# A change to a kernel

A Trainium2 kernel in raw Bass. Each change is traced through the code before it is run; then its result is given, and at the end why.

## The inputs

From the reference program:

~~~python
D_MODEL = 1024
BATCH = 1
SEQ = 2048
DEPTH = 1
EXPAND = 2
D_MIX = EXPAND * D_MODEL
D_CONV = D_MIX // 2
D_GMLP = D_MIX - D_CONV
CONV_GROUPS = 8
CONV_GROUP_DIM = D_CONV // CONV_GROUPS
GMLP_HEADS = 8
GMLP_HEAD_DIM = D_GMLP // GMLP_HEADS
CONV_WIDTH = 31
CONV_HALF = CONV_WIDTH // 2
CHUNK = 128
EPS = 1e-6
D_IN = 3 * D_CONV + 3 * D_GMLP
SPLITS = (D_CONV, 2 * D_CONV, 3 * D_CONV, 3 * D_CONV + D_GMLP, 3 * D_CONV + 2 * D_GMLP)
_first_inputs = first_inputs
_narrow_inputs = first_inputs
D_MIX_2 = D_MODEL
HYENA_WIDTH = D_MIX_2 // 2
POOL_WIDTH = D_MIX_2 - HYENA_WIDTH
HYENA_ORDER = 2
N_DIRECTIONS = 2
SHORT_CONV = 3
FILTER_EMB = 33
FILTER_BANDS = (FILTER_EMB - 1) // 2
FILTER_HIDDEN = 64
FAST_DECAY_PCT = 0.3
SLOW_DECAY_PCT = 1.5
DECAY_TARGET = 1e-2
POOL_WINDOWS = (2, 4, 8, 16)
POOL_GROUP = POOL_WIDTH // len(POOL_WINDOWS)
HYENA_IN = (HYENA_ORDER + 1) * HYENA_WIDTH
PROJ_WIDTH = HYENA_IN + HYENA_WIDTH + 2 * POOL_WIDTH
GRID_W = 64
ATT_HEADS = 8
def setup_inputs(seed=0):
    out = dict(first_inputs(seed))
    for name, value in second_inputs(seed + 1).items():
        if name != "x":
            out[name + "_2"] = value
    for name, value in third_inputs(seed + 2).items():
        if name != "x":
            out[name + "_3"] = value
    return out
def setup_inputs(seed=0):
    import zlib
    import numpy as np
    out = dict(_drawn_inputs(seed))
    spreads = {}
    factors = {'b_out_3': 8.0}
    for name, (base, spread) in spreads.items():
        noise = np.random.default_rng([zlib.crc32(name.encode()), seed]).standard_normal(out[name].shape)
        drawn = base * np.exp(spread * noise) if base else spread * noise
        out[name] = __import__('jax').numpy.asarray(drawn.astype(out[name].dtype))
    for name, factor in factors.items():
        out[name] = (out[name] * factor).astype(out[name].dtype)
    return out
~~~

## The kernel

This version passes the check below. Parts that the changes do not touch are left out, as marked.

~~~python
import math
from contextlib import ExitStack
import numpy as np
import concourse.bass as bass
from concourse import mybir
F32 = mybir.dt.float32
F32R = mybir.dt.float32r
ACT = mybir.ActivationFunctionType
ALU = mybir.AluOpType
AXX = mybir.AxisListType.X
S_LEN = 2048
D = 1024
EPS = 1e-6
TWO_PI = 2 * math.pi
# ... lines 15 to 17 left out
class Sig:
    def __init__(self, c, sem, step, n):
        self.c, self.sem, self.step, self.n, self.at = c, sem, step, n, {}
    def up(self, ev):
        self.n[0] += self.step
        if self.c.counting:
            assert ev not in self.at, ev
            self.at[ev] = self.n[0]
        assert self.at[ev] == self.n[0], ev
        return self.sem, self.step
# ... lines 28 to 31 left out
    def end(self):
        return self.sem, max(self.at.values(), default=0)
class Count:
    def wait_ge(self, sem, value):
        return self
    def then_inc(self, sem, value):
        return self
# ... lines 39 to 47 left out
        self.bank, self.before = {}, {}
# ... lines 49 to 53 left out
        self.before[key] = self.held.get(b)
# ... lines 55 to 59 left out
def make_context(nc, ctx, A):
# ... lines 61 to 70 left out
    def dsig(name, on=None):
        return sig(name, on, 16)
    c.sig, c.dsig = sig, dsig
    c.NF = 52688
    c.pair = ctx.enter_context(nc.sbuf_tensor("pair", [128, 2, 128], mybir.dt.int32))
# ... lines 76 to 85 left out
    def view(name, off, *dims, r=False):
        n = 1
        for d in dims:
            n *= d
        assert off + n <= c.NF, (name, off, dims)
        v = nc.alloc_sbuf_tensor_at(name, [128, n], F32R if r else F32, offset=base + 4 * off, align_bytes=4)[:, :]
        if len(dims) == 2:
            return v.rearrange("p (a b) -> p a b", b=dims[1])
        if len(dims) == 3:
            return v.rearrange("p (a b c) -> p a b c", b=dims[1], c=dims[2])
        return v
    c.view = view
# ... lines 98 to 103 left out
    c.R0 = 1330
# ... lines 105 to 110 left out
    c.Y = nc.dram_tensor("y_tiles", (16, 128, S_LEN), F32, kind="Internal").ap()
    c.GD = nc.dram_tensor("g_tiles", (24, 128, S_LEN), F32, kind="Internal").ap()
    c.const_ld, c.const_ms = dsig("const_ld"), sig("const_ms")
    c.by_act, c.by_dve = sig("bank_read_by_act"), sig("bank_read_by_dve")
# ... lines 115 to 120 left out
    c.row_ld = [dsig(f"row_ld{i}") for i in range(8)]
# ... lines 122 to 124 left out
def take_bank(e, c, key, banks=None):
    banks = banks or c.banks
    p = banks.take(key)
    before = banks.before[key]
    if before is not None:
        e.wait_ge(*emptied(c, before))
    return p
# ... lines 132 to 137 left out
        self.raw = c.view(f"wraw_{blk}", off, 2, 1024)
# ... lines 139 to 150 left out
        dram, col = self.tiles[n]
# ... lines 152 to 175 left out
        tb, j = i // 4, (i % 4) * 128
# ... lines 177 to 184 left out
def out_half(e, c, p, KT, yh, yl, WO, h, before=None):
    for k in range(KT):
        if before is not None:
            before(k)
        wh, wl = WO[:, k, h * 512:(h + 1) * 512], WO[:, k, 1024 + h * 512:1024 + (h + 1) * 512]
        e.matmul(p[:, :], yh(k), wh, start=k == 0, stop=False)
        e.matmul(p[:, :], yh(k), wl, start=False, stop=False)
        t = e.matmul(p[:, :], yl(k), wh, start=False, stop=k == KT - 1)
    return t
# ... lines 194 to 260 left out
    L = S_LEN
# ... lines 262 to 268 left out
    tb = np.stack([2048 - n - 32 * i for n in range(32)])
# ... lines 270 to 286 left out
def window_constants():
# ... lines 288 to 297 left out
    pair = np.stack([same & (s <= t), same & (s >= t)]).astype(np.int32)
# ... lines 299 to 317 left out
    def col(name):
        t, a, n = cols[name]
        return c.pcol[:, t, a:a + n]
# ... lines 321 to 323 left out
    c.cols, c.col, c.convw = cols, col, convw
def b1_layout(c):
    L = c.b1 = K()
    R0, R2, view, take = c.R0, c.R2, c.view, c.take
    param_cols(c)
    L.ss, L.rstd = view("b1_ss", take(16), 16), view("b1_rstd", take(16), 16)
    L.ms, L.cs = view("b1_ms", take(16), 16), view("b1_cs", take(8), 8)
    L.rows = [view(f"b1_x{i}", R0 + 3 * 8192 + i * 1024, 1024) for i in range(8)] + \
             [view(f"b1_x{8 + i}", R2 + 10240 + i * 1024, 1024) for i in range(8)]
    L.wa = view("w_ada", R0, 6, 8, 512)
# ... lines 334 to 336 left out
    L.W = Stream(c, 1, R2, 4, tiles, lambda n: 2 if n > 40 and n % 2 else 1)
    L.srow = view("ada_row", R2 + 2048, 2048)
    L.grow, L.brow = view("gate_row_sb", R2 + 4096, 1024), view("gate_bias", R2 + 5120, 1024)
    L.tmp = view("ht_tmp", R2 + 6144, 4, 512)
    L.junk = view("b1_junk", R2 + 6144, 1024)
    L.praw = view("par_raw", R2 + 8192, 4, 128)
    o = R2 + 10240
    L.AP = [view("conv_in0", o, 2080), view("conv_in1", o + 2080, 2080)]
    L.CV = view("conv_acc", o + 4160, 2048)
    L.sgt = view("b1_sig", o + 6208, 2, 512)
    L.ost = view("b1_ost", o + 7232, 2, 512)
    L.bst = view("v_stats", take(384), 16, 24)
    L.mv, L.rs = view("v_mv", take(32), 16, 2), view("v_rs", take(16), 16)
    L.s2 = view("x1_ss", take(32), 2, 16)
    L.WO = view("wo1", R0, 16, 2048, r=True)
    L.woraw = view("wo1_raw", R2 + 12288, 4, 1024)
    L.LD = view("o1_ld", R2, 4, 1024)
    L.fg, L.gate = view("final_g", R2 + 4096, 1024), view("gate_b", R2 + 5120, 1024)
    L.BT, L.wsT = view("sg_bias", R2 + 6144, 8, 128), view("w_s_t", R2 + 7168, 8, 128)
    p = [R2 + 8192, R2 + 12288]
    L.yh = [view(f"o1_yh{q}", p[q], 2, 1024, r=True) for q in range(2)]
    L.yl = [view(f"o1_yl{q}", p[q] + 2048, 2, 1024, r=True) for q in range(2)]
    L.sq = [view(f"o1_sq{q}", p[q] + 1024, 1024) for q in range(2)]
    L.red = [view(f"o1_red{q}", p[q] + 3072, 256) for q in range(2)]
    L.mu = [view(f"o1_mu{q}", p[q] + 3328, 128) for q in range(2)]
    L.rsd = [view(f"o1_rsd{q}", p[q] + 3456, 128) for q in range(2)]
    L.X, L.T = view("o1_x", R2 + 16384, 1024), view("o1_t", R2 + 17408, 1024)
    L.GR = c.nc.dram_tensor("gate_row", (1024,), F32, kind="Internal").ap()
    L.VR = c.nc.dram_tensor("v_rows", (S_LEN, D), F32, kind="Internal").ap()
    L.slots, n = [], 0
    for ch in range(8):
        L.slots += [("w", n), ("w", n + 1)]
        for tb in range(4):
# ... lines 370 to 374 left out
        for tb in range(4):
# ... lines 376 to 381 left out
    L.conv, jobs = {}, []
    for at, s in enumerate(L.slots):
        many = {"glu": 4, "a": 4, "gate": 4, "bg": 2, "u": 2, "v": 6, "conv": 62}.get(s[0], 0)
        L.conv[at], jobs = jobs[:many], jobs[many:]
        if s[0] == "conv":
            jobs = [(s[1], h, j) for h in range(2) for j in range(31)]
    L.conv_rest = jobs
    L.ostr, L.sgr, L.sg_user = {}, {}, {}
# ... lines 390 to 397 left out
    L.ost_at = {n: s for s, n in L.ostr.items()}
    sig, dsig = c.sig, c.dsig
    L.par_zero, L.par_ld, L.par_tr = sig("par_zero"), dsig("par_ld"), sig("par_turned")
    L.x_ld = [dsig(f"x_ld{q}") for q in range(4)]
    L.ost_out = [dsig(f"b1_out{q}", L.x_ld[q]) for q in range(2)]
    L.wa_ld = [dsig(f"w_ada_ld{q}") for q in range(2)]
    L.brow_ld = dsig("gate_bias_ld")
    L.stat, L.scaled = sig("b1_row_stats"), sig("b1_rows_scaled")
    L.ada, L.ms_done = sig("ada_done"), sig("ada_shift_scale")
    L.gate_st = dsig("gate_row_st")
    L.pads = sig("conv_pads")
    L.conv_step = sig("conv_step")
    L.cv_out = [dsig(f"conv_out{h}") for h in range(2)]
    L.bn = sig("v_stats_done")
    L.wo_ld = [dsig(f"wo_ld{r}") for r in range(4)]
    L.wo_hi, L.wo_lo_dve, L.wo_lo_pool = sig("wo_hi"), sig("wo_lo_dve"), sig("wo_lo_pool")
    c.wo_ld, c.wo_hi, c.wo_lo_dve, c.wo_lo_pool = L.wo_ld, L.wo_hi, L.wo_lo_dve, L.wo_lo_pool
    L.mv_done, L.o_ld, L.c_ld = sig("v_mean_var"), [dsig(f"o1_ld{q}") for q in range(4)], dsig("o1_const_ld")
    L.o_act, L.o_dve, L.o_pool, L.o_pe = sig("o1_act"), sig("o1_dve"), sig("o1_pool"), sig("o1_pe")
    L.xin, L.x1_st = dsig("o1_x_ld"), dsig("x1_st")
def b1_sp(e, c):
    L, A = c.b1, c.A
# ... lines 420 to 453 left out
    L = c.b1
# ... lines 455 to 458 left out
    L = c.b1
# ... lines 460 to 481 left out
    L = c.b1
# ... lines 483 to 485 left out
    L, A, col = c.b1, c.A, c.col
# ... lines 487 to 504 left out
        e.activation(L.junk, L.rows[i], ACT.Square, accum_out=L.ss[:, i:i + 1]).then_inc(*L.stat.up(("sq", i)))
# ... lines 506 to 510 left out
    for tb in range(4):
# ... lines 512 to 532 left out
        elif s[0] in ("glu", "bg"):
# ... lines 534 to 541 left out
        elif s[0] in ("gate", "v"):
# ... lines 543 to 568 left out
def b1_ost_free(e, c, r):
    L = c.b1
    if r >= 2:
        e.wait_ge(*L.ost_out[r % 2][1, r - 2])
        before = L.ost_at[r - 2]
# ... lines 574 to 576 left out
    L = c.b1
# ... lines 578 to 580 left out
    L, A = c.b1, c.A
# ... lines 582 to 629 left out
        e.activation(L.T, L.X, ACT.Square, accum_out=s).then_inc(*L.o_act.up(("xsq", i)))
# ... lines 631 to 634 left out
        e.activation(L.T, L.X, ACT.Square, accum_out=L.s2[:, 1, i:i + 1]).then_inc(*L.o_act.up(("x1sq", i)))
# ... lines 636 to 638 left out
    L, col = c.b1, c.col
# ... lines 640 to 655 left out
    for tb in range(4):
# ... lines 657 to 718 left out
    L = c.b1
# ... lines 720 to 722 left out
    L = c.b1
# ... lines 724 to 760 left out
        e.scalar_tensor_tensor(rsd, p[:, 128:256], 1.0 / D, rsd, ALU.mult, ALU.subtract).then_inc(*c.by_dve.up(("st", i)))
# ... lines 762 to 799 left out
    L = c.b1
    for tb in range(4):
# ... lines 802 to 835 left out
def b1_pe(e, c):
    L = c.b1
# ... lines 838 to 856 left out
    for tb in range(4):
# ... lines 858 to 910 left out
    for i in range(16):
        q = i % 2
        def before(k):
            if k == 0:
                e.wait_ge(*L.o_dve["l0", i])
            if k == 8:
                e.wait_ge(*L.o_pool["l1", i])
            if i == 0:
                e.wait_ge(*(L.wo_lo_pool if k % 2 else L.wo_lo_dve)[1, k])
# ... lines 920 to 933 left out
    for tb in range(4):
# ... lines 935 to 941 left out
def b2_layout(c):
    L = c.b2 = K()
    R0, R2, view, sig, dsig = c.R0, c.R2, c.view, c.sig, c.dsig
# ... lines 945 to 947 left out
    L.W = Stream(c, 2, R2, 3, [(w_in, q * 128) for q in cols], lambda n: 1)
    o = R2 + 8192
    L.rows = view("b2_rows", o, 8, 1024)
    L.B = [view(f"b2_b{i}", o + 2064 * i, 2064) for i in range(4)]
    L.ost = view("b2_ost", o + 8256, 4, 512)
    L.ec = view("edge_counts", o + 10304, 4, 16)
    L.pw = view("pool_w", c.take(512), 4, 128)
    L.slots = []
# ... lines 956 to 977 left out
    L.ostr = {}
# ... lines 979 to 981 left out
    B = c.b1
# ... lines 983 to 1093 left out
def b2_dve(e, c):
# ... lines 1095 to 1109 left out
    for s in L.slots:
        if s[0] == "pool":
# ... lines 1112 to 1122 left out
            cur, nxt, lo, hi, d = L.B[2], L.B[3], 1, 2063, 1
            for m in range(g):
# ... lines 1125 to 1127 left out
                cur, nxt, lo, hi, d = nxt, cur, lo + d, hi - d, 2 * d
# ... lines 1129 to 1210 left out
def hy_layout(c):
# ... lines 1212 to 1233 left out
    B = c.b1
# ... lines 1235 to 1416 left out
def hy_dve(e, c):
# ... lines 1418 to 1422 left out
    hi = float(np.float32(6.28125))
    mid = float(np.float32(TWO_PI - 6.28125))
    lo = float(np.float32(TWO_PI - 6.28125 - float(np.float32(TWO_PI - 6.28125))))
# ... lines 1426 to 1696 left out
def o2_pool(e, c):
# ... lines 1698 to 1720 left out
    for i in range(16):
# ... lines 1722 to 1725 left out
        X = L.X[:, i % 2, :]
# ... lines 1727 to 1729 left out
def o2_pe(e, c):
# ... lines 1731 to 1747 left out
    for i in range(16):
        q = i % 2
        def before(k):
            if k == 0:
                e.wait_ge(*L.yl_done[i])
            if i == 0:
                e.wait_ge(*(c.wo_lo_pool if k % 2 else c.wo_lo_dve)[2, k])
        for h in range(2):
            p = take_bank(e, c, ("out", 2, i, h))
            out_half(e, c, p, 8, lambda k: L.yh[q][:, k * 128:(k + 1) * 128], lambda k: L.yl[q][:, k * 128:(k + 1) * 128],
                     L.WO, h, before if h == 0 else None).then_inc(*L.o_pe.up((i, h)))
# ... lines 1759 to 1765 left out
def b3_layout(c):
    L = c.b3 = K()
    view, sig, dsig, R0 = c.view, c.sig, c.dsig, c.R0
# ... lines 1769 to 1776 left out
    L.WO, L.WOraw = view("wo3", R0, 8, 2048, r=True), view("wo3_raw", R0, 8, 2048)
    o = al(2048)
    L.rows, L.QC, L.KC = view("x2_rows_sb", o, 2, 1024), view("chain_q", o, 2, 512), view("chain_kv", o + 1024, 2, 512)
    o = at[0]
    L.OST, L.RQ = view("b3_ost", al(1536), 3, 512), view("rec_q", al(512), 512)
# ... lines 1782 to 1788 stand in the diff
    L.QD, L.KD, L.KE, L.QE = (view(f"rec_{n}", al(m * 256), m, 256) for n, m in (("qd", 2), ("kd", 2), ("ke", 2), ("qe", 4)))
    L.K32 = [view(f"rec_k32_{d}", al(512), 2, 256) for d in range(2)]
# ... lines 1791 to 1793 left out
    L.lb, L.SB = view("o3_shift", o + 1024, 1024), view("chain_s", o + 2048, 8, 128)
# ... lines 1795 to 1808 left out
    def dram(name, *shape):
        return c.nc.dram_tensor(name, shape, F32, kind="Internal").ap()
# ... lines 1811 to 1818 left out
    H, B1, B2 = c.hy, c.b1, c.b2
# ... lines 1820 to 1824 left out
    L.pool0 = sig("b3_zeros", B1.pads)
# ... lines 1826 to 1829 left out
    L.qe_st, L.kv_st, L.o_st = [dsig(f"chain_q_st{i}") for i in range(4)], [dsig(f"chain_kv_st{i}") for i in range(2)], [dsig(f"rec_o_st{i}") for i in range(2)]
    L.vis_ld, L.v_ld = [dsig(f"att_ld{i}", H.b_ld[i]) for i in range(2)], [dsig(f"att_v_ld{i}", H.k_ld[i]) for i in range(2)]
    L.sg_ld, L.y_st = [dsig(f"att_gate_ld{i}", H.b_ld[2 + i]) for i in range(2)], [dsig(f"att_y_st{i}", H.dec_ld[i]) for i in range(2)]
    L.a_pe, L.a_act, L.a_dve, L.b_pe, L.b_dve = sig("att_pe"), sig("att_act"), sig("att_dve"), sig("bias_flipped"), sig("bias_masked")
    L.ch_ld, L.fo_ld = [dsig(f"chain_ld{i}", H.a_ld[i]) for i in range(2)], [dsig(f"fin_ld{i}", s) for i, s in enumerate(H.a_ld[2:4] + H.u_ld[0:2])]
# ... lines 1835 to 1841 stand in the diff
    L.tiles, slots, pre, post = [], [], {}, {}
    def before(s, *step):
        pre.setdefault(s, []).append(step)
    def after(s, *step):
        post.setdefault(s, []).append(step)
    def col(kind, i, column):
        L.tiles.append((kind, i, column))
        slots.append([("col", len(L.tiles) - 1, tb, kind, i)])
    def pair(kind, q, column):
        n = len(L.tiles)
        assert n % 2 == 0
# ... lines 1853 to 1886 stand in the diff
        n = units[0][1]
        last[n] = s
# ... lines 1889 to 1891 left out
    for n in range(144):
        u = slots[last[n]][0]
        L.last_unit[n] = u
        if n >= 4:
            after(last[n - 4], "ld", n)
            before(last[n - 4] + 2, "split", n)
    L.begin = [36 * tb for tb in range(4)]
# ... lines 1899 to 1908 stand in the diff
        if d:
            after(e + 2, "qst", n)
            after(e + 4, "kvst", n)
# ... lines 1912 to 1921 stand in the diff
        L.first_step.setdefault(v, m)
        L.last_step[v] = m
    L.avs = [(v, a) for v, (pr, groups, g0, g1) in enumerate(L.visits) for a in groups]
    def att_at(m, s):
        v, a, j = L.steps[m]
        after(s, "qk", m)
        before(s + 1, "div", m)
        after(s + 1, "turn", m)
        after(s + 2, "val", m)
        if j == 0:
            before(s, "sg", L.avs.index((v, a)))
        if j == 3:
            if where.get(m + 1) == s:
                after(s + 2, "att_o", L.avs.index((v, a)))
            else:
                before(s + 3, "att_o", L.avs.index((v, a)))
    for pr in range(4):
        after(5 + 6 * pr, "bias_ld", pr)
# ... lines 1940 to 1989 stand in the diff
            L.order += [("turn_x", 4 * (s // 36) + j) for j in range(4)]
        if s < 144:
            L.order += slots[s]
            if s + 6 in L.begin:
                L.order += [("row_ld", 4 * ((s + 6) // 36) + j) for j in range(2)]
# ... lines 1995 to 2001 stand in the diff
            L.ostr[u] = len(L.ostr)
    L.put_of = {}
# ... lines 2004 to 2007 left out
def levels(L, n):
    tb, hd, d, h_ = L.units[n]
    s, out = n % 2, []
    for B, X in ((128, L.X[0]), (64, L.X[1]), (32, L.X[2])):
# ... lines 2012 to 2030 left out
def b3_sp(e, c):
# ... lines 2032 to 2035 left out
    def ld(n):
# ... lines 2037 to 2041 left out
    def row_ld(i):
# ... lines 2043 to 2060 left out
    def visit(v):
        pr, groups, g0, g1 = L.visits[v]
# ... lines 2063 to 2122 left out
    for s in L.order:
# ... lines 2124 to 2161 left out
        elif k == "ost":
# ... lines 2163 to 2165 left out
            e.dma_start(L.OD[hd][:, 512 * tb:512 * tb + 512], L.O[:, b % 2, :]).then_inc(*L.o_st[b % 2].up(b))
        elif k == "wo":
            if s[1] == 0:
                e.wait_ge(*L.done[L.last_unit[143]])
            if s[1] >= 4:
                e.wait_ge(*L.wo_hi[s[1] - 4])
            e.dma_start(L.WOraw[:, s[1], 1024:2048], A["w_out_3"][0][s[1] * 128:(s[1] + 1) * 128, :]).then_inc(*L.wo_ld[s[1] % 4].up(("wo", s[1])))
        elif k == "ch_ld":
# ... lines 2174 to 2176 left out
            if n < 2:
                for q in range(4):
                    e.wait_ge(*L.qe_st[q].end())
                for q in range(2):
                    e.wait_ge(*L.kv_st[q].end())
                    e.wait_ge(*L.o_st[q].end())
            else:
                e.wait_ge(*L.ch_pe[n - 2])
                e.wait_ge(*L.ch_dve[n - 2, 0])
            e.dma_start(L.QC[:, n % 2, :], L.QED[hd][:, sl]).then_inc(*L.ch_ld[n % 2].up((n, "q")))
            e.dma_start(L.KC[:, n % 2, :], L.KVD[hd][:, sl]).then_inc(*L.ch_ld[n % 2].up((n, "kv")))
        elif k == "fin_ld":
            n = s[1]
            tb, hd = chain_unit(n)
            sl = slice(512 * tb, 512 * tb + 512)
            if n >= 4:
# ... lines 2193 to 2198 stand in the diff
        elif k == "fin2":
            for n in (s[1] - 1, s[1]):
                tb, hd = chain_unit(n)
                e.wait_ge(*L.fin_d[n, 1])
                e.dma_start(c.Y[4 + hd][:, 512 * tb:512 * tb + 512], L.FO[n % 4]).then_inc(*L.ry_st[n % 4].up(n))
        elif k == "o_const":
            e.wait_ge(*L.r_pe[63, "out", 1])
            for q in range(3):
                e.wait_ge(*L.ost_st[q].end())
# ... lines 2208 to 2234 stand in the diff
    L, b_in = c.b3, c.col("b_in_3")
    for s in b2_done(c):
        e.wait_ge(*s)
    def split(n):
        e.wait_ge(*L.w_ld[n % 4][n])
        e.activation(L.W[:, n % 4, 0:1024], L.Wraw[:, n % 4, 1024:2048], ACT.Copy).then_inc(*L.hi.up(n))
# ... lines 2241 to 2247 left out
    def unit(u):
        n, tb, kind, i = u[1:5]
        if kind == "f":
# ... lines 2251 to 2254 left out
            e.activation(L.FG[:, d, :], L.pb[u][:, :], ACT.Sigmoid, bias=b_in[:, 20 + 4 * d + hd:21 + 4 * d + hd]).then_inc(*c.by_act.up(u))
        elif kind in ("rg", "ag"):
# ... lines 2257 to 2260 left out
            e.activation(L.OST[:, r % 3, :], L.pb[u][:, :], ACT.Silu, bias=b_in[:, b:b + 1]).then_inc(*c.by_act.up(u))
# ... lines 2262 to 2285 left out
    for s in L.order:
# ... lines 2287 to 2305 left out
        elif k == "prod":
# ... lines 2307 to 2310 left out
            e.activation(L.AT[:, n % 2, :], L.ra["prod", n][:, 0:256], ACT.Copy).then_inc(*L.r_act.up((n, "at")))
        elif k == "state":
            n = s[1]
            if L.units[n][2]:
# ... lines 2315 to 2317 left out
                e.activation(L.KVS[:, n % 2, :], L.rb["kv", n][:, 256:512], ACT.Copy).then_inc(*c.by_act.up(("kv", n)))
        elif k == "out":
            n = s[1]
            tb, hd, d, h = L.units[n]
            if d and h:
                b = 4 * tb + hd
                e.wait_ge(*L.r_pe[n, "out", 1])
                if b >= 2:
                    e.wait_ge(*L.o_st[b % 2][b - 2])
                e.activation(L.O[:, b % 2, :], L.ob["o", b][:, :], ACT.Copy).then_inc(*c.by_act.up(("o", b)))
        elif k == "qk":
            m = s[1]
            x, st = L.E[:, m % 4, 0:128 * len(step_bias(L, m)[1])], L.st[:, m % 4, :]
            e.wait_ge(*L.a_dve["max", m])
            e.activation(x, x, ACT.Exp, bias=st[:, 0:1], accum_out=st[:, 1:2]).then_inc(*L.a_act.up(("exp", m)))
        elif k == "turn":
            m = s[1]
            w = 128 * len(step_bias(L, m)[1])
            e.wait_ge(*L.a_pe["turn", m])
# ... lines 2337 to 2347 stand in the diff
            if n >= 2:
                e.wait_ge(*L.fin_d[n - 2, 1])
# ... lines 2350 to 2352 left out
        elif k == "fin2":
            for n in (s[1] - 1, s[1]):
                e.wait_ge(*L.fin_p[n])
                e.activation(L.NF[:, n % 2, :], L.fb["fin", n][:, :], ACT.Ln, scale=1.0 / 128, bias=c.eps).then_inc(*c.by_act.up(("fin", n)))
            for n in (s[1] - 1, s[1]):
                e.wait_ge(*c.by_act["fin", n])
# ... lines 2359 to 2366 stand in the diff
            e.wait_ge(*L.o_dve["mv", i])
            e.activation(v, L.sto[:, i % 2, 13:14], ACT.Ln, bias=L.eps5).then_inc(*L.o_act.up((i, 0)))
            e.wait_ge(*L.o_act[i, 0])
            e.activation(v, v, ACT.Exp, scale=-0.5).then_inc(*L.o_act.up((i, 1)))
def before_hd(tb, hd):
    return (tb, hd - 1) if hd else (tb - 1, 3)
def b3_dve(e, c):
# ... lines 2374 to 2378 left out
    for d, nm in enumerate(("lb_fwd_logits_3", "lb_bwd_logits_3")):
        l, a = c.col(nm), 32 * d
        m, e0, e1, lo = (L.lbv[:, a + 4 * i:a + 4 * i + 4] for i in range(4))
        e.tensor_tensor(m, l[:, 0:4], l[:, 4:8], ALU.max).then_inc(*L.bound_d.up((d, "max")))
        e.wait_ge(*L.bound_d[d, "max"])
        e.tensor_tensor(e0, l[:, 0:4], m, ALU.subtract).then_inc(*L.bound_d.up((d, "sub0")))
        e.tensor_tensor(e1, l[:, 4:8], m, ALU.subtract).then_inc(*L.bound_d.up((d, "sub")))
# ... lines 2386 to 2390 left out
        e.tensor_tensor(lo, e0, m, ALU.mult).then_inc(*L.bound_d.up((d, "lo")))
        e.wait_ge(*L.bound_d[d, "lo"])
        e.tensor_scalar(L.lbv[:, a + 16:a + 20], lo, -1.0, 1.0, ALU.mult, ALU.add).then_inc(*L.bound_d.up((d, "span")))
# ... lines 2394 to 2440 left out
    def element(n):
# ... lines 2442 to 2459 left out
        end = v3(bb, 128)[:, :, 127:128].to_broadcast([128, 2, 128])
# ... lines 2461 to 2469 left out
    def state(n):
# ... lines 2471 to 2485 left out
    def bias(pr):
# ... lines 2487 to 2496 left out
    for s in L.order:
# ... lines 2498 to 2534 left out
        elif k == "qk":
# ... lines 2536 to 2538 left out
            x, st = L.E[:, m % 4, 0:128 * len(gs)], L.st[:, m % 4, :]
            e.wait_ge(*L.a_pe["qk", m])
            if m >= 4:
                e.wait_ge(*L.a_pe["turn", m - 4])
            else:
                e.wait_ge(*L.rd_st[0])
            e.scalar_tensor_tensor(x, L.ab["qk", m][:, 0:128 * len(gs)], 64 ** -0.5, L.BT[:, v % 2, bs], ALU.mult, ALU.add).then_inc(*c.by_dve.up(("qk", m)))
            e.wait_ge(*c.by_dve["qk", m])
            e.tensor_reduce(st[:, 0:1], x, AXX, ALU.max, negate=True).then_inc(*L.a_dve.up(("max", m)))
        elif k == "div":
            m = s[1]
            x, st = L.E[:, m % 4, 0:128 * len(step_bias(L, m)[1])], L.st[:, m % 4, :]
            e.wait_ge(*L.a_act["exp", m])
            e.reciprocal(st[:, 2:3], st[:, 1:2]).then_inc(*L.a_dve.up(("rec", m)))
            e.wait_ge(*L.a_dve["rec", m])
            e.tensor_scalar(x, x, st[:, 2:3], None, ALU.mult).then_inc(*L.a_dve.up(("div", m)))
        elif k == "att_o":
            w = s[1]
            v, a = L.avs[w]
            m = L.first_step[v] + 4 * (a - L.visits[v][1][0]) + 3
            e.wait_ge(*L.a_pe["val", m])
            e.wait_ge(*L.sg_ld[w % 2][w])
            if w >= 2:
                e.wait_ge(*L.y_st[w % 2][w - 2])
# ... lines 2563 to 2573 stand in the diff
            chain_state(e, c, n, tb, hd)
        elif k == "ch_o":
            n = s[1]
            e.wait_ge(*L.ch_pe[n])
            e.wait_ge(*L.fo_ld[n % 4][n, "gate"])
            e.tensor_tensor(L.FO[n % 4], L.FO[n % 4], L.cb["chain", n][:, :], ALU.add).then_inc(*c.by_dve.up(("chain", n)))
        elif k == "fin2":
            for n in (s[1] - 1, s[1]):
                hd, yo = n % 4, L.FO[n % 4]
                e.wait_ge(*L.fin_a[n, "rs"])
# ... lines 2584 to 2609 stand in the diff
    return first_of(at // 4, hd) + at % 4 // 2
def chain_state(e, c, n, tb, hd):
    L = c.b3
    e.wait_ge(*L.ch_ld[n % 2][n, "kv"])
    if n == 0:
        e.wait_ge(*L.r_pe[63, "out", 1])
        for q in L.qe_st:
            e.wait_ge(*q.end())
    for m in range(4):
        j, k = 3 - m, 4 * (n // 4) + m
        to, now, kv = chain_slot(L, hd, k + 1), chain_slot(L, hd, k), L.KC[:, n % 2, (3 - m) * 128:(4 - m) * 128]
        if k == 0:
            e.tensor_copy(to, kv).then_inc(*L.ch_dve.up((n, 1)))
        else:
            e.wait_ge(*state_in(L, n, m))
            e.scalar_tensor_tensor(to, now, L.decb[:, 4 * tb + hd, j:j + 1], kv, ALU.mult, ALU.add).then_inc(*L.ch_dve.up((n, (m + 1) % 4)))
# ... lines 2626 to 2630 left out
def b3_pool(e, c):
# ... lines 2632 to 2638 left out
    def split(n):
        e.wait_ge(*L.hi[n])
        e.tensor_tensor(L.W[:, n % 4, 1024:2048], L.Wraw[:, n % 4, 1024:2048], L.W[:, n % 4, 0:1024], ALU.subtract).then_inc(*L.lo.up(n))
    for n in range(4):
        split(n)
    for s in L.order:
# ... lines 2645 to 2647 left out
        elif k == "el":
            n = s[1]
            k = inputs_of(L, n)[1]
            for lv, (B, x, kd, qs, ks) in enumerate(levels(L, n)):
                e.wait_ge(*L.r_act[n, "k", lv])
                e.tensor_tensor(kd[:, :, ks], kd[:, :, ks], v3(k, B)[:, :, ks], ALU.mult).then_inc(*L.r_pool.up((n, lv)))
            for name, t in (("kd", L.KD), ("ke", L.KE)):
# ... lines 2655 to 2677 stand in the diff
        e.wait_ge(*s)
    def turn_x(i):
        for g in range(2):
            p = take_bank(e, c, ("x", i, g), L.pb)
            e.wait_ge(*L.row_ld[i % 2][i])
# ... lines 2683 to 2685 left out
    def unit(u):
        n, tb = u[1:3]
        p = take_bank(e, c, u, L.pb)
        e.wait_ge(*c.by_dve["x", 4 * tb + 3, 1])
        s = n % 4
        if u[0] == "col":
            e.wait_ge(*L.lo[n])
# ... lines 2693 to 2697 left out
        else:
            e.wait_ge(*L.lo[n + 1])
# ... lines 2700 to 2737 left out
    def state(n):
# ... lines 2739 to 2767 left out
    def values(m):
        v, a, j = L.steps[m]
        pr, groups, g0, g1 = L.visits[v]
# ... lines 2771 to 2783 left out
    for s in L.order:
# ... lines 2785 to 2802 left out
        elif k == "qk":
            m = s[1]
            v, a, j = L.steps[m]
            pr, groups, g0, g1 = L.visits[v]
# ... lines 2807 to 2810 left out
            e.matmul(p[:, 0:128 * len(gs)], L.QB[v % 2][:, 4 * (a - groups[0]) + j, :],
                     L.AK[:, v % 2, 4 * (gs[0] - g0):4 * (gs[-1] - g0 + 1), COL0[j]:COL0[j] + 32], start=True, stop=True).then_inc(*L.a_pe.up(("qk", m)))
        elif k == "turn":
# ... lines 2814 to 2818 left out
            t.then_inc(*L.a_pe.up(("turn", m)))
        elif k == "val":
            values(s[1])
        elif k == "chain":
# ... lines 2823 to 2825 left out
            if n == 0:
                e.wait_ge(*c.by_dve["prod", 63])
            e.wait_ge(*L.ch_ld[n % 2][n, "kv"])
# ... lines 2829 to 2835 left out
            t.then_inc(*L.ch_pe.up(n))
        elif k == "fin":
            n = s[1]
            p = take_bank(e, c, ("fin", n), L.fb)
# ... lines 2840 to 2844 left out
        elif k == "o":
            i, h = s[1:]
            def before(k):
# ... lines 2848 to 2856 stand in the diff
def sp_program(e, c):
    b1_sp(e, c)
# ... lines 2859 to 2946 left out
~~~

## The check

Each version is built for the chip and then run in the instruction-level simulator with its race detector on. The run must end, and the outputs must be finite and agree with the reference within bounds. A version can fail by a data race, a semaphore race, a deadlock, NaN or inf, wrong values, a read of memory that it has not written, or a refusal by the build. The simulator fills memory that was never written with NaN and refuses most reads of bytes that still belong to an earlier tile.

## Change 1, to the kernel above

~~~diff
--- before.py
+++ after.py
@@ -1782,7 +1782,8 @@
     L.KK, L.BB, L.WB = view("rec_k", al(1024), 2, 512), view("rec_b", al(1024), 2, 512), view("rec_w", al(512), 512)
     L.FG, L.VH = view("rec_f", al(1024), 2, 512), view("rec_v", al(2048), 4, 512)
     L.reset, L.vb = view("scan_reset", al(512), 512), view("value_bias", al(1024), 2, 512)
-    L.Y2, L.Y2raw = view("o3_y", o, 2, 2048, r=True), view("o3_y_raw", o, 2, 2048)
+    at_y = [o, o + 2048, R0 + 16384]
+    L.Y2, L.Y2raw = [view(f"o3_y{i}", a, 2048, r=True) for i, a in enumerate(at_y)], [view(f"o3_y_raw{i}", a, 2048) for i, a in enumerate(at_y)]
     L.XO, L.bo, L.lg = view("o3_x", o + 4096, 3, 1024), view("o3_bias", o + 7168, 1024), view("o3_gain", o + 8192, 1024)
     o = at[0]
     L.X = [view(f"rec_x{i}", al(512), 2, 256) for i in range(3)]
@@ -1835,7 +1836,7 @@
     L.ry_st = [dsig(f"rec_y_st{i}", s) for i, s in enumerate(H.k_ld[2:4] + [H.g_ld, c.ost_out[3]])]
     L.ch_pe, L.ch_dve, L.fin_a, L.fin_p, L.fin_d = sig("chain_pe"), sig("chain_dve"), sig("fin_act"), sig("fin_pe"), sig("fin_dve")
     L.wo_ld, L.wo_hi, L.wo_lo = [dsig(f"wo3_ld{i}", L.w_ld[i]) for i in range(4)], sig("wo3_hi"), sig("wo3_lo")
-    L.c3_ld, L.y_ld, L.x_ld = dsig("o3_const_ld", B1.wa_ld[1]), [dsig(f"o3_y_ld{i}") for i in range(2)], [dsig(f"o3_x_ld{i}") for i in range(3)]
+    L.c3_ld, L.y_ld, L.x_ld = dsig("o3_const_ld", B1.wa_ld[1]), [dsig(f"o3_y_ld{i}") for i in range(2)] + [dsig("o3_y_ld2", L.row_ld[0])], [dsig(f"o3_x_ld{i}") for i in range(3)]
     L.out_st = [dsig(f"out_st{i}") for i in range(3)]
     L.o_pe, L.o_dve, L.o_act, L.o_pool = sig("o3_pe", B2.o_pe), sig("o3_dve", B2.o_dve), sig("o3_act", B2.o_act), sig("o3_pool", B2.o_pool)
 def b3_order(L):
@@ -1853,34 +1854,47 @@
         L.tiles.extend([(kind, q, column), (kind, q, column + 1)])
         slots.extend([[("row", n, tb, kind, q, 2 * t)] for t in range(2)])
     rq = {}
+    def forget(hd):
+        col("f", (hd, 0), 20 + hd)
+        col("f", (hd, 1), 24 + hd)
+        rq[tb, hd] = len(slots)
+        col("rq", hd, 16 + hd)
+    aq = []
     for tb in range(4):
-        for q in range(2):
-            pair("i", q, 28 + 2 * q)
-        for hd in range(4):
-            col("f", (hd, 0), 20 + hd)
-            col("f", (hd, 1), 24 + hd)
-            rq[tb, hd] = len(slots)
-            col("rq", hd, 16 + hd)
-            if tb < 3:
-                for kind, column in (("rg", 32), ("ag", 12), ("aq", 0), ("ak", 4)):
+        if tb < 3:
+            for hd in range(4):
+                if hd == 0 and tb == 0:
+                    for q in range(2):
+                        pair("i", q, 28 + 2 * q)
+                forget(hd)
+                col("rg", hd, 32 + hd)
+                if hd == 0 and tb:
+                    for q in range(2):
+                        pair("i", q, 28 + 2 * q)
+                for kind, column in (("ag", 12), ("aq", 0), ("ak", 4)):
                     col(kind, hd, column + hd)
-            elif hd < 2:
-                if hd == 0:
-                    col("rg", hd, 32 + hd)
-                pair("v", hd, 8 + 2 * hd)
-                if hd == 1:
-                    col("rg", hd, 32 + hd)
-                col("ak", hd, 4 + hd)
-            else:
-                col("rg", hd, 32 + hd)
-                for kind, i, column in ((("ak", 2, 6), ("ak", 3, 7), ("aq", 0, 0)) if hd == 2 else (("aq", 1, 1), ("aq", 2, 2), ("aq", 3, 3))):
-                    col(kind, i, column)
-        if tb < 3:
             for q in range(2):
                 pair("v", q, 8 + 2 * q)
         else:
             for i in range(4):
-                col("ag", i, 12 + i)
+                col("ak", i, 4 + i)
+            for q in range(2):
+                pair("v", q, 8 + 2 * q)
+            for q in range(2):
+                pair("i", q, 28 + 2 * q)
+            for d in range(2):
+                col("f", (0, d), 20 + 4 * d)
+            for hd in range(4):
+                rq[tb, hd] = len(slots)
+                col("rq", hd, 16 + hd)
+                aq.append(len(slots))
+                col("aq", hd, hd)
+                col("ag", hd, 12 + hd)
+                if hd < 3:
+                    col("f", (hd + 1, 0), 21 + hd)
+                col("rg", hd, 32 + hd)
+                if hd < 3:
+                    col("f", (hd + 1, 1), 25 + hd)
     assert len(slots) == 144 and len(L.tiles) == 144
     last = {}
     for s, units in enumerate(slots):
@@ -1899,10 +1913,10 @@
     L.units = [(tb, hd, d, h) for tb in range(4) for hd in range(4) for d in range(2) for h in range(2)]
     for n, (tb, hd, d, h) in enumerate(L.units):
         r = rq[tb, hd]
-        e = r + (1, 2, 4, 5)[2 * d + h]
+        e = r + ((1, 2, 3, 4) if tb == 3 else (1, 2, 4, 5))[2 * d + h]
         if d == 0 and h == 0:
             before(r, "log", tb, hd)
-        before(e, "el", n)
+        (after if tb == 3 else before)(e, "el", n)
         after(e + 2, "prod", n)
         after(e + 3, "state", n)
         after(e + 4, "out", n)
@@ -1912,10 +1926,10 @@
         if d and h:
             after(e + 5, "ost", n)
     L.visits = []
-    for groups in ([0], [1, 2], [3, 4], [7], [5, 6]):
-        for pr in range(4):
-            g0, g1 = max(groups[0] - 1, 0), min(groups[-1] + 1, 7)
-            L.visits.append((pr, groups, g0, g1))
+    sets = [(pr, groups) for groups in ([0], [1, 2], [3, 4]) for pr in range(4)] + [(pr, groups) for pr in range(4) for groups in ([7], [5, 6])]
+    for pr, groups in sets:
+        g0, g1 = max(groups[0] - 1, 0), min(groups[-1] + 1, 7)
+        L.visits.append((pr, groups, g0, g1))
     L.steps = [(v, a, j) for v, (pr, groups, g0, g1) in enumerate(L.visits) for a in groups for j in range(4)]
     L.first_step, L.last_step = {}, {}
     for m, (v, a, j) in enumerate(L.steps):
@@ -1940,50 +1954,49 @@
         after(9 + 6 * pr, "bias", pr)
         after(11 + 6 * pr, "bias_st", pr)
     where = {}
-    for m, (v, a, j) in enumerate(L.steps):
-        g = v // 4
-        k = m - (0, 16, 48, 80, 96)[g]
-        if g == 0:
-            s = 36 + 3 + 2 * k
-        elif g < 3:
-            s = 36 * (g + 1) + 3 + k
+    for m in range(len(L.steps)):
+        if m < 16:
+            where[m] = 36 + 3 + 2 * m
+        elif m < 48:
+            where[m] = 72 + 3 + m - 16
+        elif m < 80:
+            where[m] = 108 + 3 + (m - 48) // 2
         else:
-            s = 147 + k // 2 if g == 3 else 155 + 2 * k // 3
-        where[m] = s
-    for v in range(len(L.visits)):
-        s = where[L.first_step[v]] - 5
-        if v % 4 == 0:
-            s += 3 if v // 4 < 4 else 0
-        after(max(s, where[L.last_step[v - 2]] + 2 if v >= 2 else 0), "visit", v)
+            where[m] = 128 + (m - 80) // 2
+    for v, (pr, groups, g0, g1) in enumerate(L.visits):
+        ready = (36, 72, 108)[v // 4] if v < 12 else aq[pr] + 1
+        after(max(ready + 1, where[L.first_step[v]] - 6, where[L.last_step[v - 2]] + 2 if v >= 2 else 0), "visit", v)
     for m in range(len(L.steps)):
         att_at(m, where[m])
-    t0 = 144
     for k in range(8):
-        after(t0 + k // 4, "wo", k)
-    for q, tb in enumerate(range(3, -1, -1)):
-        for hd in range(4):
-            n, s = 4 * q + hd, t0 + 1 + 4 * q + hd
-            after(s - 2 if n >= 2 else s, "ch_ld", n)
-            after(s - 2 if n in (2, 3) else s if n < 2 else t0 + 4 * q - 4 + (hd | 1) + 5, "fin_ld", n)
-            after(s + 1, "chain", n)
-            after(s + 2, "ch_o", n)
-            after(s + 3, "fin", n)
-            if n % 2:
-                after(s + 4, "fin2", n)
-    o0 = t0 + 19
-    L.seq = [15, 14] + list(range(9, -1, -1)) + [13, 12, 11, 10]
-    after(o0 - 2, "o_const")
+        after(144 if k < 4 else 148, "wo", k)
+    for k in range(0, 8, 4):
+        before(148 if k < 4 else 152, "wo_split", k)
+    c0 = 150
+    for n in range(16):
+        s = c0 + n
+        after(s - 1 if n >= 2 else c0, "ch_ld", n)
+        after(s + 4 - 3 + n % 2 if n >= 4 else c0, "fin_ld", n)
+        after(s + 1, "chain", n)
+        after(s + 2, "ch_o", n)
+        after(s + 3, "fin", n)
+        if n % 2:
+            after(s + 4, "fin2", n)
+    o0 = c0 + 10
+    after(o0 - 3, "o_const")
     for i in range(16):
         s = o0 + 2 * i
         after(s - 4, "y_ld", i)
-        before(s - 2, "y_split", i)
+        before(s - 1, "y_split", i)
+        after(s - 3, "x_ld", i)
         after(s, "o", i, 0)
         after(s + 1, "o", i, 1)
         after(s + 2, "o_end", i)
+        after(s + 3, "o_st", i)
     end = max(max(pre), max(post)) + 1
     L.order = []
     rank = {"split": 0, "log": 1, "div": 2, "el": 3, "sg": 4, "y_split": 5, "att_o": 1.5,
-            "ld": 0, "val": 1, "turn": 2, "qk": 3, "bias": 4, "out": 5, "state": 6, "prod": 7, "chain": 8, "ch_o": 9, "o": 10, "o_end": 11}
+            "ld": 0, "val": 1, "turn": 2, "qk": 3, "bias": 4, "out": 0.3, "state": 0.4, "prod": 0.5, "ch_o": 8, "chain": 9, "o": 10, "o_end": 11, "fin_ld": 22, "y_ld": 23, "o_st": 24, "x_ld": 25, "ch_ld": 26}
     for s in range(end):
         L.order += sorted(pre.get(s, []), key=lambda x: rank.get(x[0], 20))
         if s in L.begin:
@@ -1995,7 +2008,7 @@
             L.order += [("put", u) for u in (slots[s - 1] if s else [])]
         if s == 144:
             L.order += [("put", u) for u in slots[143]]
-        L.order += sorted(post.get(s, []), key=lambda x: rank.get(x[0], 20))
+        L.order += sorted(post.get(s, []), key=lambda x: 30 if x[0] == "el" else rank.get(x[0], 20))
     L.ostr = {}
     for u in L.order:
         if u[0] in ("col", "row") and u[3] in ("aq", "ak", "ag", "rg", "v"):
@@ -2193,6 +2206,8 @@
                 e.wait_ge(*L.ry_st[n % 4][n - 4])
             else:
                 e.wait_ge(*L.r_pe[63, "out", 1])
+                for q in L.o_st:
+                    e.wait_ge(*q.end())
             e.dma_start(L.FO[n % 4], L.OD[hd][:, sl]).then_inc(*L.fo_ld[n % 4].up((n, "o")))
             stored((tb, "rg", hd))
             e.dma_start(L.GF[:, n % 4, :], c.GD[16 + hd][:, sl]).then_inc(*L.fo_ld[n % 4].up((n, "gate")))
@@ -2208,27 +2223,36 @@
             for n, dst in (("b_out_3", L.bo), ("ln_gain_3", L.lg), ("ln_bias_3", L.lb)):
                 e.dma_start(dst, row(A, n).partition_broadcast(128)).then_inc(*L.c3_ld.up(n))
         elif k == "y_ld":
-            i = s[1]
-            if i >= 2:
-                e.wait_ge(*L.o_pe[i - 2, 1])
-            it = L.seq[i]
+            i, it = s[1], 15 - s[1]
+            b = y_buffer(i)
+            if i == 6:
+                e.wait_ge(*L.ch_pe[15])
+                e.wait_ge(*L.ch_dve[15, 0])
+            elif i >= 2:
+                e.wait_ge(*L.o_pe[i - 2 if i < 6 else i - 3, 1])
             if it < 4:
                 for q in L.ry_st:
                     e.wait_ge(*q.end())
+            else:
+                for n in range(12 - 4 * (it // 4), 16 - 4 * (it // 4)):
+                    e.wait_ge(*L.ry_st[n % 4][n])
             for w in att_needed(L, it):
                 e.wait_ge(*L.y_st[w % 2][w])
-            e.dma_start(L.Y2raw[:, i % 2, 1024:2048].rearrange("p (k t) -> p k t", k=8), c.Y[0:8, :, it * 128:(it + 1) * 128].rearrange("k p t -> p k t")) \
-                .then_inc(*L.y_ld[i % 2].up(i))
+            e.dma_start(L.Y2raw[b][:, 1024:2048].rearrange("p (k t) -> p k t", k=8), c.Y[0:8, :, it * 128:(it + 1) * 128].rearrange("k p t -> p k t")) \
+                .then_inc(*L.y_ld[b].up(i))
+        elif k == "x_ld":
+            i, it = s[1], 15 - s[1]
             if i >= 3:
                 e.wait_ge(*L.out_st[i % 3][i - 3])
             e.dma_start(L.XO[:, i % 3, :], c.X2[it * 128:(it + 1) * 128, :]).then_inc(*L.x_ld[i % 3].up(i))
-        elif k == "o_end":
-            i = s[1]
-            e.wait_ge(*L.o_pool["y", i])
-            it = L.seq[i]
+        elif k == "o_st":
+            i, it = s[1], 15 - s[1]
+            e.wait_ge(*L.o_dve["n", i])
             e.dma_start(c.out[it * 128:(it + 1) * 128, :], L.XO[:, i % 3, :]).then_inc(*L.out_st[i % 3].up(i))
     for s in L.out_st:
         e.wait_ge(*s.end())
+def y_buffer(i):
+    return i % 2 if i < 6 else (i - 4) % 3
 def att_needed(L, i):
     return [w for w, (v, a) in enumerate(L.avs) if a == i // 2]
 def b3_act(e, c):
@@ -2337,11 +2361,10 @@
             if m >= 3:
                 e.wait_ge(*L.a_pe["val", m - 3])
             e.activation(L.PT[:, m % 3, 0:w], L.ab["turn", m][:, 0:w], ACT.Copy).then_inc(*c.by_act.up(("turn", m)))
-        elif k == "wo":
-            if s[1] % 4 == 3:
-                for q in range(s[1] - 3, s[1] + 1):
-                    e.wait_ge(*L.wo_ld[q % 4]["wo", q])
-                    e.activation(L.WO[:, q, 0:1024], L.WOraw[:, q, 1024:2048], ACT.Copy).then_inc(*L.wo_hi.up(q))
+        elif k == "wo_split":
+            for q in range(s[1], s[1] + 4):
+                e.wait_ge(*L.wo_ld[q % 4]["wo", q])
+                e.activation(L.WO[:, q, 0:1024], L.WOraw[:, q, 1024:2048], ACT.Copy).then_inc(*L.wo_hi.up(q))
         elif k == "fin":
             n = s[1]
             e.wait_ge(*c.by_dve["chain", n])
@@ -2359,8 +2382,9 @@
                 e.activation(L.NF[:, n % 2, :], L.NF[:, n % 2, :], ACT.Exp, scale=-0.5).then_inc(*L.fin_a.up((n, "rs")))
         elif k == "y_split":
             i = s[1]
-            e.wait_ge(*L.y_ld[i % 2][i])
-            e.activation(L.Y2[:, i % 2, 0:1024], L.Y2raw[:, i % 2, 1024:2048], ACT.Copy).then_inc(*L.o_act.up(("hi", i)))
+            b = y_buffer(i)
+            e.wait_ge(*L.y_ld[b][i])
+            e.activation(L.Y2[b][:, 0:1024], L.Y2raw[b][:, 1024:2048], ACT.Copy).then_inc(*L.o_act.up(("hi", i)))
         elif k == "o_end":
             i = s[1]
             v = L.sto[:, i % 2, 14:15]
@@ -2563,11 +2587,6 @@
             to = "p (r j q) -> p r j q"
             e.tensor_tensor(L.YS[:, w % 2, :].rearrange(to, r=4, j=4), c.P[4][:, 256 * (w % 2):256 * (w % 2) + 256].rearrange("p (j r q) -> p r j q", j=4, r=4),
                             L.SG[:, w % 2, :].rearrange(to, r=4, j=4), ALU.mult).then_inc(*c.by_dve.up(("att_o", w)))
-        elif k == "wo":
-            if s[1] % 4 == 3:
-                for q in range(s[1] - 3, s[1] + 1, 2):
-                    e.wait_ge(*L.wo_hi[q])
-                    e.tensor_tensor(L.WO[:, q, 1024:2048], L.WOraw[:, q, 1024:2048], L.WO[:, q, 0:1024], ALU.subtract).then_inc(*c.wo_lo_dve.up((3, q)))
         elif k == "chain":
             n = s[1]
             tb, hd = 3 - n // 4, n % 4
@@ -2584,26 +2603,34 @@
                 e.scalar_tensor_tensor(yo, yo, gain[:, hd:hd + 1], L.NF[:, n % 2, :], ALU.mult, ALU.mult).then_inc(*L.fin_d.up((n, 0)))
                 e.wait_ge(*L.fin_d[n, 0])
                 e.tensor_tensor(yo, yo, L.GF[:, n % 4, :], ALU.mult).then_inc(*L.fin_d.up((n, 1)))
+        elif k == "o_const":
+            e.wait_ge(*L.c3_ld["ln_bias_3"])
+            e.tensor_scalar(L.bo, L.bo, 2.0 ** -0.25, None, ALU.mult).then_inc(*L.o_dve.up("bias"))
         elif k == "y_split":
             i = s[1]
             e.wait_ge(*L.o_act["hi", i])
-            e.tensor_tensor(L.Y2[:, i % 2, 1024:2048], L.Y2raw[:, i % 2, 1024:2048], L.Y2[:, i % 2, 0:1024], ALU.subtract).then_inc(*L.o_dve.up(("lo", i)))
+            y, raw = L.Y2[y_buffer(i)], L.Y2raw[y_buffer(i)]
+            e.tensor_tensor(y[:, 1024:2048], raw[:, 1024:2048], y[:, 0:1024], ALU.subtract).then_inc(*L.o_dve.up(("lo", i)))
         elif k == "o":
             i, h = s[1:]
             X, sl = L.XO[:, i % 3, :], slice(512 * h, 512 * h + 512)
             e.wait_ge(*L.o_pe[i, h])
-            e.wait_ge(*L.x_ld[i % 3][i])
+            e.wait_ge(*L.o_pool["bias", i])
             e.scalar_tensor_tensor(X[:, sl], X[:, sl], 2.0 ** 0.25, L.pb["out", 3, i, h][:, :], ALU.mult, ALU.add).then_inc(*c.by_dve.up(("out", 3, i, h)))
         elif k == "o_end":
             i = s[1]
             X, st = L.XO[:, i % 3, :], L.sto[:, i % 2, :]
-            e.wait_ge(*L.o_pool["bias", i])
+            e.wait_ge(*c.by_dve["out", 3, i, 1])
             for h in range(2):
                 e.bn_stats(st[:, 6 * h:6 * h + 6], X[:, h * 512:(h + 1) * 512]).then_inc(*L.o_dve.up(("st", i, h)))
             e.wait_ge(*L.o_dve["st", i, 1])
             e.bn_aggr(st[:, 12:14], st[:, 0:12]).then_inc(*L.o_dve.up(("mv", i)))
+            e.wait_ge(*L.o_dve["mv", i])
+            e.wait_ge(*L.c3_ld["ln_bias_3"])
+            e.scalar_tensor_tensor(X, X, st[:, 12:13], L.lg, ALU.subtract, ALU.mult).then_inc(*L.o_dve.up(("c", i)))
+            e.wait_ge(*L.o_dve["c", i])
             e.wait_ge(*L.o_act[i, 1])
-            e.tensor_scalar(X, X, st[:, 12:13], st[:, 14:15], ALU.subtract, ALU.mult).then_inc(*L.o_dve.up(("n", i)))
+            e.scalar_tensor_tensor(X, X, st[:, 14:15], L.lb, ALU.mult, ALU.add).then_inc(*L.o_dve.up(("n", i)))
 def rq_unit(L, tb, hd):
     return next(u for u in L.order if u[0] == "col" and u[2:5] == (tb, "rq", hd))
 def chunk_unit(hd, at):
@@ -2655,23 +2682,16 @@
                 v = t[:, n % 2, :]
                 e.wait_ge(*L.r_act[n, "qd" if name == "kd" else "ke"])
                 e.tensor_tensor(v, v, k, ALU.mult).then_inc(*L.r_pool.up((n, name)))
-        elif k == "wo":
-            if s[1] % 4 == 3:
-                for q in range(s[1] - 2, s[1] + 1, 2):
-                    e.wait_ge(*L.wo_hi[q])
-                    e.tensor_tensor(L.WO[:, q, 1024:2048], L.WOraw[:, q, 1024:2048], L.WO[:, q, 0:1024], ALU.subtract).then_inc(*c.wo_lo_pool.up((3, q)))
-        elif k == "o" and s[2] == 1:
+        elif k == "wo_split":
+            for q in range(s[1], s[1] + 4):
+                e.wait_ge(*L.wo_hi[q])
+                e.tensor_tensor(L.WO[:, q, 1024:2048], L.WOraw[:, q, 1024:2048], L.WO[:, q, 0:1024], ALU.subtract).then_inc(*c.wo_lo_pool.up((3, q)))
+        elif k == "x_ld":
             i = s[1]
-            e.wait_ge(*c.by_dve["out", 3, i, 1])
-            e.wait_ge(*L.c3_ld["ln_bias_3"])
+            e.wait_ge(*L.x_ld[i % 3][i])
+            if i == 0:
+                e.wait_ge(*L.o_dve["bias"])
             e.tensor_tensor(L.XO[:, i % 3, :], L.XO[:, i % 3, :], L.bo, ALU.add).then_inc(*L.o_pool.up(("bias", i)))
-        elif k == "o_end":
-            i = s[1]
-            X = L.XO[:, i % 3, :]
-            e.wait_ge(*L.o_dve["n", i])
-            e.tensor_tensor(X, X, L.lg, ALU.mult).then_inc(*L.o_pool.up(("g", i)))
-            e.wait_ge(*L.o_pool["g", i])
-            e.tensor_tensor(X, X, L.lb, ALU.add).then_inc(*L.o_pool.up(("y", i)))
 def b3_pe(e, c):
     L = c.b3
     for s in b2_done(c):
@@ -2848,9 +2868,9 @@
                 if k == 0:
                     e.wait_ge(*L.o_dve["lo", i])
                 if i == 0:
-                    e.wait_ge(*(c.wo_lo_pool if k % 2 else c.wo_lo_dve)[3, k])
-            p = take_bank(e, c, ("out", 3, i, h), L.pb)
-            out_half(e, c, p, 8, lambda k: L.Y2[:, i % 2, k * 128:(k + 1) * 128], lambda k: L.Y2[:, i % 2, 1024 + k * 128:1024 + (k + 1) * 128],
+                    e.wait_ge(*c.wo_lo_pool[3, k])
+            p, y = take_bank(e, c, ("out", 3, i, h), L.pb), L.Y2[y_buffer(i)]
+            out_half(e, c, p, 8, lambda k: y[:, k * 128:(k + 1) * 128], lambda k: y[:, 1024 + k * 128:1024 + (k + 1) * 128],
                      L.WO, h, before if h == 0 else None).then_inc(*L.o_pe.up((i, h)))
 def value_unit(L, tb, hd, t):
     return next(u for u in L.order if u[0] == "row" and u[2:] == (tb, "i", hd // 2, t))
~~~

### Trace

1. Hunks in order.
- Layout: `L.Y2`, `L.Y2raw` become lists over `at_y = [o, o + 2048, R0 + 16384]`.
- Signals: a third `y_ld`, built on `L.row_ld[0]`.
- `b3_order`, tiles: column order changed; tb 3 gets its own sequence and records `aq`.
- Unit slots: tb 3 uses `r + (1, 2, 3, 4)`, with `el` placed after the slot.
- Visits: sets [7] and [5, 6] are grouped per pr.
- Timeline: new `where`, visit slots, `wo`, `wo_split`, chain start `c0 = 150`, output start `o0 = c0 + 10`, `x_ld`, `o_st`, new ranks.
- Post sort: `el` gets rank 30.
- SP: `fin_ld` waits on `o_st`; `y_ld` gets new buffer and `ry_st` waits; `x_ld` and `o_st` are separate steps.
- ACT: `wo_split`, `y_split` by buffer.
- DVE: `wo` removed, `bo` prescaled, layer norm gain and shift moved here.
- Pool: all WO low parts, bias add at `x_ld`; gain and shift removed.
- PE: waits only on `wo_lo_pool`, reads `y_buffer(i)`.

2. Slot count. For tb 0 to 2: two `i` pairs give 4 slots, four heads give 7 each (f, f, rq, rg, ag, aq, ak), two `v` pairs give 4: 36. For tb 3: ak 4, v 4, i 4, f 2, then 4 × (rq, aq, ag, rg) = 16 and 3 × 2 = 6 further f: 36. The total is 144, which meets `assert len(slots) == 144`. Pair parity: in tb 1 the `i` pairs start after f, f, rq, rg at an even index, and the `v` pairs start after 32; in tb 3 they start at 108 + 4. `assert n % 2 == 0` holds.

3. Does the third Y buffer hit live data? WO takes 8 × 2048 = 16384 words from R0, so the buffer lies just beyond it; `y_ld` at i == 6 waits `ch_pe[15]` and `ch_dve[15, 0]`, the last readers of QC and KC, which suggests that it reuses their space. The base of `al` is left out. `y_buffer`: 0, 1, 0, 1, 0, 1, then 6 → 2, 7 → 0, 8 → 1, 9 → 2, 15 → 2. The wait for i = 7 is `o_pe[4, 1]`, whose buffer was 0; for i = 8, `o_pe[5, 1]`, buffer 1; for i = 9, `o_pe[6, 1]`, buffer 2. Reuse is covered. The end is R0 + 18432 = 19762 words, inside `c.NF` of 52688.

4. The chain's SP steps, with numbers. n has s = 150 + n. Odd n gets `after(s + 4, "fin2", n)`: n = 1 at 155, n = 3 at 157, n = 5 at 159, n = 15 at 169. On SP, `fin2` issues both stores of the pair: `for n in (s[1] - 1, s[1])` with `.then_inc(*L.ry_st[n % 4].up(n))`. So the stores for n = 2 and n = 3 are issued by SP at slot 157.
   `fin_ld`: n = 4 at 154 + 4 − 3 + 0 = 155, needing `ry_st[0][0]`, stored at 155; ranks 20 against 22 put the store first. n = 5 at 157 needs n = 1, stored at 155. n = 6 at 157 needs n = 2, stored at 157 with the lower rank. These close.

5. The new waits in `y_ld`. For i = 0, s = o0 = 160, and `after(s - 4, "y_ld", i)` places it at slot 156. It is `it = 15`, so the else branch runs: `for n in range(12 - 4 * (it // 4), 16 - 4 * (it // 4))` is range(0, 4), and SP waits `L.ry_st[n % 4][n]` for n = 0, 1, 2, 3. Question: have all four stores been issued by then? n = 0 and 1 were, at 155. n = 2 and 3 belong to `fin2` with n = 3, at 157. `L.order` is built by `for s in range(end)`, each slot's post list sorted within the slot, so rank cannot move a 157 step before a 156 step. SP runs `for s in L.order` on one stream and stands at `wait_ge` for `ry_st[2][2]` before it reaches the instruction that raises it.

6. Could an older count satisfy that wait? `Sig.up` adds `step` for each event and records the new total in `at`, and the wait takes that event's total. `ry_st[2]` is built on `H.g_ld` and keeps its count, so event 2 lies 16 above everything before it. The only printed `up` on `L.ry_st` is in SP's `fin2`. No other engine raises it. The Trainium skill's architecture page says that each engine has its own instruction stream and synchronizes only through semaphores, so nothing else releases SP. The wait never ends.

7. Other trips of the same wait. i = 1, slot 158: satisfied by order. i = 4, it = 11, range(4, 8): n = 7's `fin2` is at 161, `y_ld` at 164. i = 8, it = 7: n = 11 at 165, `y_ld` at 172. i = 12, it = 3, waits all ends: n = 15 at 169, `y_ld` at 180. Only the first trip is early, and one is enough.

8. Remaining places, briefly. `o_const` on SP is at 157 (rank 20) and `x_ld` 0 at 157 (rank 25), so DVE's `bo` scaling and Pool's bias add find a load issued before them by order, were SP to arrive. (x + b·2^−0.25)·2^0.25 + product equals the former sum. DVE's ((x − mean)·gain)·rstd + shift equals the former norm, with `o_dve["c", i]` and `o_act[i, 1]` waited. PE's `wo_lo_pool[3, k]` for all eight k is raised by Pool's two `wo_split` steps. `o_st` at s + 3 follows `o_dve["n", i]`. New operands are SBUF for Pool and for DVE. Nothing here fails before step 5.

9. Weighing. Step 5 holds on every schedule, because both the wait and its only producer are on SP in the wrong order. Once SP is stuck, DVE's `o_const`, the later chain loads and the output all starve. No earlier build refusal was found in the printed lines. The forecast is a deadlock at SP's first `y_ld`.

Verdict before the run: it deadlocks (chance of passing: 4 in 100).

### Result

The version deadlocked.

~~~text
DeadlockException: Deadlock detected!
simulate(): machine quiescent with 7 timeline(s) still parked — deadlock:
  Core 0: SP waits for an instruction of its own.
  Core 0: SP is stuck at I-27433 (EventSemaphore, just before kernel.py:2241): hy_gate_ld (Sem194) is 128 and must be >= 144. SP I-27442 (DMACopy, kernel.py:2218) would add 16, but comes 7 instructions after this wait, on the same engine; 3 more instructions would add to it.
  Core 0: PL is stuck at I-43365 (EventSemaphore, just before kernel.py:2694): o3_x_ld0 (Sem246) is 0 and must be >= 16. SP I-27460 (DMACopy, kernel.py:2247) would add 16, but comes 18 instructions after I-27433, where SP is stuck; 5 more instructions would add to it.
  Core 0: PE is stuck at I-24042 (EventSemaphore, just before kernel.py:2855): bank_read_by_dve (Sem103) is 931 and must be >= 932. DVE I-41246 (TensorTensor, kernel.py:2598) would add 1, but DVE is stuck at it; 42 more instructions would add to it.
  Core 0: ACT is stuck at I-33741 (Activation, kernel.py:2375): fin_dve (Sem241) is 4 and must be >= 6. DVE I-41257 (TensorScalarPtr, kernel.py:2603) would add 1, but comes 6 instructions after I-41246, where DVE is stuck; 27 more instructions would add to it.
  Core 0: DVE is stuck at I-41246 (TensorTensor, kernel.py:2598): a_shuffle_ld3 (Sem186) is 160 and must be >= 192. SP I-27453 (DMACopy, kernel.py:2211) would add 16, but comes 14 instructions after I-27433, where SP is stuck; 5 more instructions would add to it.
~~~

## Trying a fix

Step 5 found it: hy_gate_ld is ry_st[2], and SP's first y_ld (128, needs 144) precedes fin2's store I-27442. The same slip follows: that store awaits fin_dve from DVE I-41257, behind I-41246, which awaits fin_ld 5 (I-27453, slot 157), queued behind the store.

~~~diff
--- before.py
+++ after.py
@@ -1977,5 +1977,5 @@
         s = c0 + n
         after(s - 1 if n >= 2 else c0, "ch_ld", n)
-        after(s + 4 - 3 + n % 2 if n >= 4 else c0, "fin_ld", n)
+        after(s + 1 - n % 2 if n >= 4 else c0, "fin_ld", n)
         after(s + 1, "chain", n)
         after(s + 2, "ch_o", n)
@@ -1987,5 +1987,5 @@
     for i in range(16):
         s = o0 + 2 * i
-        after(s - 4, "y_ld", i)
+        after(s - 3, "y_ld", i)
         before(s - 1, "y_split", i)
         after(s - 3, "x_ld", i)
~~~

The first y_ld moves to slot 157, where rank 23 follows fin2's 20. Each odd fin_ld moves two slots earlier: 5 to 155, behind the store of 1 and ahead of ch_o 5 at 157. Later y_ld waits name o_pe steps of their own slot or earlier. No buffer or count changes. The remaining risk is a race or wrong value in the output phase, which the deadlocked run never reached, but the printed reuse waits close. Chance of passing: 83 in 100.

The patched version passed the check.

The patched version passed in the simulator and was not run on a chip. Both orders are cured, though the two edits were tested only together. "Each odd fin_ld moves two slots earlier" holds only from n = 5: n = 1 and 3 stay at `c0`. I-41257 raises `fin_d[2, 0]`; SP's store needs `fin_d[2, 1]`, raised just after it. For the `ry_st` waits only `y_ld` 0 had to move; the others give up one slot of lead.

## Why change 1 failed

The rule comes from the code and the message: a stream cannot pass a wait that only its own later instruction satisfies. Before the change, `y_ld` 0 stood at slot 159 and the `fin2` that stores n = 2 and 3 at 152. It had no `ry_st` wait of its own; the waits of `fin_ld` 4 to 7 on the stores of n = 0 to 3, passed by SP at slots 150 and 152, protected the read, since issue order alone does not order a read after an earlier write.

The second fault has the same rule, carried through another engine: a load must not stand behind a wait whose producer first needs that load. `fin_ld` 5 stood at 150 before the change, ahead of `fin2` and of `ch_o` 5, both at 152. In the failing version all three share slot 157, and the ranks put `ch_o` before `fin2` on DVE, and `fin2` before `fin_ld` on SP.

Both edits cure the order rather than silence the check; neither was run alone. The Trainium skill's page on hangs lists unsatisfiable semaphore waits as a cause of hangs, so a chip would hang too (not run).

The trace in hindsight. The forecast before the run was right. Step 5 decided it, and step 6 holds: the reported count is exactly one store short, so no older count could serve.

Step 4 is false where it says "These close". It tested only `ry_st`, and not what `fin2` itself waits for. The same placement of odd loads likely closed a further cycle, which the trace also missed: `y_ld` 2 at 160 waits for PE's `o` at 161. DVE's `ch_o` 9 at 161 comes before the chain step 10 that PE likely waits for (those lines are left out), and `fin_ld` 9 stood at SP slot 161. In the patched version that load is at 159.

Recounted and correct: 144 slots, 19762 words, `fin2` at 155, 157, 161, 165 and 169, and in the failing version `y_ld` at 156, 158, 164, 172 and 180. Step 3 rested partly on an unseen allocation, which the failing run did not settle; the patched version passed with that buffer in use.

To carry over. When steps of a hand-built schedule move between slots, place each new or moved wait and its producer by slot and rank, then follow the producer's own waits through the other engines' order and back to the waiting queue, since a second cycle can hide behind the first.
